# A change to a kernel

A Trainium2 kernel in raw Bass. Each change is traced through the code before it is run; then its result is given, and at the end why.

## The inputs

From the reference program:

~~~python
D_MODEL = 1024
BATCH = 1
SEQ = 512
DEPTH = 1
DEC_BATCH = 8
DEC_SEQ = 8
PAST_LEN = 4096
PAGE_SIZE = 128
N_META = 16
EPS = 1e-6
GLA_HEADS = 4
GLA_DK = 64
GLA_DV = 128
GLA_KW = GLA_HEADS * GLA_DK
GLA_VW = GLA_HEADS * GLA_DV
GLA_RANK = 16
GLA_TAU = 16.0
GLA_CHUNK = 16
SSD_HEADS = 8
SSD_HEADDIM = 64
SSD_INNER = SSD_HEADS * SSD_HEADDIM
SSD_GROUPS = 2
SSD_REP = SSD_HEADS // SSD_GROUPS
SSD_DSTATE = 128
SSD_CONV = 4
SSD_CHUNK = 64
CONV_DIM = SSD_INNER + 2 * SSD_GROUPS * SSD_DSTATE
MIX_WIDTH = GLA_VW + SSD_INNER
PEER_HEADS = 8
PEER_NKEYS = 128
PEER_EXPERTS = PEER_NKEYS * PEER_NKEYS
PEER_QDIM = 128
PEER_TOPK = 16
PEER_BLOCK = 256
IN_SPLITS = (GLA_KW, GLA_KW, GLA_VW, GLA_VW, GLA_RANK, SSD_INNER, CONV_DIM, SSD_HEADS)
IN_WIDTH = GLA_KW + GLA_KW + GLA_VW + GLA_VW + GLA_RANK + SSD_INNER + CONV_DIM + SSD_HEADS
kernel_name = 'hymba_gla_ssd_peer_decoder_step'
~~~

The reference program's inputs, by name, type and shape:

~~~text
x_prompt: float32 [1, 512, 1024]
x_sample: float32 [8, 8, 1024]
state_gla: float32 [1, 8, 4, 64, 128]
state_ssm: float32 [1, 8, 8, 64, 128]
state_conv: float32 [1, 8, 3, 1024]
meta_tokens: float32 [16, 1024]
norm1_w: float32 [1, 1024]
w_in: float32 [1, 1024, 3096]
w_gk2: float32 [1, 16, 256]
b_gk2: float32 [1, 256]
gla_norm_w: float32 [1, 128]
conv_w: float32 [1, 4, 1024]
conv_b: float32 [1, 1024]
dt_bias: float32 [1, 8]
a_log: float32 [1, 8]
d_skip: float32 [1, 8]
ssd_norm_w: float32 [1, 512]
w_out: float32 [1, 1024, 1024]
norm2_w: float32 [1, 1024]
peer_wq: float32 [1, 1024, 1024]
peer_k1: float32 [1, 128, 64]
peer_k2: float32 [1, 128, 64]
peer_u: float32 [1, 16384, 1024]
peer_v: float32 [1, 16384, 1024]
final_norm_w: float32 [1024]
~~~

## The kernel

This version passes the check below. Parts that the changes do not touch are left out, as marked.

~~~python
from contextlib import ExitStack
import numpy as np
import concourse.bass as bass
from concourse import mybir
F32 = mybir.dt.float32
F32R = mybir.dt.float32r
U32 = mybir.dt.uint32
ALU = mybir.AluOpType
ACT = mybir.ActivationFunctionType
AX = mybir.AxisListType
P = 128
D = 1024
KT = D // P
META, SEQ = 16, 512
NPROMPT = META + SEQ
NSEQ, SLEN = 8, 8
T = NPROMPT + NSEQ * SLEN
HALF = T // 2
TILES = 5
EPS = 1e-6
# ... lines 21 to 26 stand in the diff
CT = CONVD // P
PH, NK, QD, TOPK = 8, 128, 128, 16
N_FEAT = 20
N_PROJ = N_FEAT + KT + PH
# ... lines 31 to 34 left out
NE = NK
ROUTE_QUADS = 3
SEGS = 1 + NSEQ
CHUNKS = (TILES - 1) * (P // C) + SEGS
PROMPT_CHUNKS = NPROMPT // C
def rows(i):
    return P if i < TILES - 1 else T - P * (TILES - 1)
def cols(i):
    return slice(P * i, P * i + rows(i))
def seg_cols(r):
# ... lines 45 to 51 stand in the diff
        out[name] = (at, at + n)
        at += n
# ... lines 54 to 60 stand in the diff
    seg_b = np.where(r < META, 0, 1 + (r - META) // SLEN)
    chunk_a = r // C
    le, gt = r[:, None] <= r[None, :], r[:, None] > r[None, :]
    same_a, same_b = chunk_a[:, None] == chunk_a[None, :], seg_b[:, None] == seg_b[None, :]
    parts = {
# ... lines 66 to 68 left out
        "neg_a": np.where(le, 0.0, -1e30), "neg_b": np.where(le & same_b, 0.0, -1e30),
        "col_a": chunk_a[:, None] == np.arange(P // C)[None, :],
# ... lines 71 to 76 stand in the diff
    ap = ap.unsqueeze(axis)
    shape = list(ap.shape)
    shape[axis] = n
    return ap.broadcast_to(shape)
def build(nc, d, o):
    base = ExitStack()
    with base:
        def sem(name):
            return base.enter_context(nc.semaphore(name))
        def sb(stack, name, shape, dt=F32):
            return stack.enter_context(nc.sbuf_tensor(name, shape, dt))
# ... lines 88 to 90 left out
        xc = h
        xn = sb(base, "xn", [P, KT, T])
        ring = sb(base, "ring", [P, 4, D])
# ... lines 94 to 100 stand in the diff
            return cst[0:r, a:b]
        def pp(name):
            a, b = PARAM_AT[name]
            return prm[:, a:b]
        ident, ones = cc("ident"), cc("ones")
        bank = [base.enter_context(nc.psum_tensor(f"bank{n}", [P, 512], F32)) for n in range(8)]
        mix_stack = ExitStack()
# ... lines 108 to 117 stand in the diff
        hist = sb(mix_stack, "hist", [P, CT, NSEQ, CONV - 1])
        tails = sb(mix_stack, "tails", [P, CT, 1 + NSEQ, CONV - 1])
# ... lines 120 to 131 left out
        S = sb(gla, "S", [P, 2, NP, DV])
# ... lines 133 to 141 left out
        wv_sb = Ef[:, 0:KT * GH * DV].rearrange("p (k n) -> p k n", k=KT)
        gsq = Ef[:, 0:GH * T].rearrange("p (h t) -> p h t", h=GH)
        ssd = ExitStack()
# ... lines 145 to 157 stand in the diff
        mix_stack.close()
        rt = ExitStack()
# ... lines 160 to 173 left out
        keys = sb(rt2, "keys", [P, NK])
# ... lines 175 to 190 left out
        G0 = sb(ex, "G0", [P, T, GRP])
        vsp0 = sb(ex, "vsp0", [P, 4, 2, D], F32R)
# ... lines 193 to 200 stand in the diff
        v_loaded = [sem(f"v_loaded{s}") for s in range(4)]
        hid_loaded = [sem(f"hid_loaded{s}") for s in range(8)]
# ... lines 203 to 212 stand in the diff
            sem, ["gk_done", "gk_copied", "gk_step", "gk_ready", "v_done", "v_copied"])
        b_done, b_copied, eb_ready, suf_done, suf_exp, ktok_done, khat_ready, qb_ready = map(
            sem, ["b_done", "b_copied", "eb_ready", "suf_done", "suf_exp", "ktok_done", "khat_ready", "qb_ready"])
        e_arg, e_exp, e_q, e_k, attn_used, attn_done, mt_ready, khm_ready = map(
            sem, ["e_arg", "e_exp", "e_q", "e_k", "attn_used", "attn_done", "mt_ready", "khm_ready"])
        s_zero, local_done, s_updated, inter_done, o_done, o_copied = map(
            sem, ["s_zero", "local_done", "s_updated", "inter_done", "o_done", "o_copied"])
# ... lines 220 to 223 left out
        pre_done, ecb_ready, wx_ready, ncum_ready, z_ready, l_exp, m_ready, ct_ready, xw_ready = map(
            sem, ["pre_done", "ecb_ready", "wx_ready", "ncum_ready", "z_ready", "l_exp", "m_ready", "ct_ready", "xw_ready"])
        y_done, y_copied, hloc_done, h_updated, xwm_ready, yz_ready = map(
            sem, ["y_done", "y_copied", "hloc_done", "h_updated", "xwm_ready", "yz_ready"])
# ... lines 228 to 234 left out
        vhi_ready, vlo_ready, gated, whi_ready, wlo_ready, acc_done, acc_added = map(
# ... lines 236 to 242 left out
        def xtok3(i):
            return xtok[0:rows(i), i, :].rearrange("p (h q) -> p h q", h=SH)
# ... lines 245 to 251 left out
        def wait_proj_evacuated(eng, n):
            m = n - 2
            if m < 0:
                return
            if proj_dst_is_dve(m):
# ... lines 257 to 262 stand in the diff
        block = base.enter_context(nc.Block())
# ... lines 264 to 270 stand in the diff
            sp.dma_start(small[:, :, :], d["wsmall"]).then_inc(small_loaded, 16)
            sp.dma_start(wgk[:, :], d["w_gk2"]).then_inc(small_loaded, 16)
            sp.dma_start(wv_sb, d["wv"]).then_inc(wv_loaded, 16)
            def load_w(n):
                if n >= 4:
                    sp.wait_ge(proj_done, n - 3)
                sp.dma_start(ring[:, n % 4, :], d["wproj"][n]).then_inc(w_loaded[n % 4], 16)
# ... lines 278 to 285 left out
            sp.dma_start(o["gla_p"], S[:, PROMPT_CHUNKS % 2, :, :]).then_inc(stored, 16)
            sp.wait_ge(s_updated, CHUNKS)
            sp.dma_start(Hsm[:, :, :], d["s_ssm"]).then_inc(hsm_loaded, 16)
            sp.dma_start(o["gla_s"], Ssm[:, :, :, :]).then_inc(stored, 16)
            sp.wait_ge(xc_ready, CT)
            sp.dma_start(o["conv_p"], tails[:, :, 0, :]).then_inc(stored, 16)
            for f in range(CT):
                sp.dma_start(o["conv_s"][:, f, :, :], tails[:, f, 1:1 + NSEQ, :]).then_inc(stored, 16)
# ... lines 294 to 309 stand in the diff
            def quad(q, b=None, x=0):
                for j in range(4):
# ... lines 312 to 375 left out
                load_group(g, 0)
                load_group(g + 1, 1)
# ... lines 378 to 432 stand in the diff
                    pe.wait_ge(v_copied, i - 1)
# ... lines 434 to 438 left out
            pe.wait_ge(dtl_copied, 1)
# ... lines 440 to 462 left out
            def attn(u):
# ... lines 464 to 467 left out
                src = E_unit[u % 3][:, 0:rows(i) * C].rearrange("p (t n) -> p t n", t=C)
# ... lines 469 to 480 left out
            for i in range(TILES):
# ... lines 482 to 490 left out
                for c in range(P // C if i < 4 else SEGS):
# ... lines 492 to 512 left out
                    for p in range(NP):
                        src = Ssm[:, c - 1, p, :] if sample else S[:, n % 2, p, :]
# ... lines 515 to 542 left out
            pe.wait_ge(g_normed, 8)
# ... lines 544 to 568 stand in the diff
                if i >= 1:
                    pe.wait_ge(y_copied, i)
                    pe.wait_ge(h_updated, i)
# ... lines 572 to 574 left out
                    pe.wait_ge(hsm_loaded, 16)
# ... lines 576 to 610 stand in the diff
                pe.wait_ge(e_ready, i + 1)
# ... lines 612 to 692 left out
            second(0, 0, first=True)
            second(1, 1)
# ... lines 695 to 701 stand in the diff
            def link(ins):
# ... lines 703 to 729 stand in the diff
            act.wait_ge(dt_step, 2)
# ... lines 731 to 733 left out
            act.activation(tmp[:, 0, :, :], tmp[:, 0, :, :], ACT.Exp, scale=-1.0).then_inc(gk_step, 1)
# ... lines 735 to 786 left out
            act.activation(gsq, mix[:, 0:GH, :], ACT.Square).then_inc(gsq_ready, 1)
            act.wait_ge(gvar_ready, 1)
            act.activation(gstat[:, 0, :], gstat[:, 0, :], ACT.Sqrt).then_inc(groot_ready, 1)
            conv_out(7)
            for i in range(TILES):
                act.wait_ge(tr_done, i + 1)
                act.activation(xtok[0:rows(i), i, :], bank[6][0:rows(i), :], ACT.Copy).then_inc(tr_copied, 1)
# ... lines 794 to 820 stand in the diff
                act.wait_ge(u_loaded[j % 4], (round_ + j // 4 + 1) * 16)
                act.activation(usp[:, j % 2, 0, :], ring[:, j % 4, :], ACT.Copy).then_inc(uhi_ready, 1)
            def quad(q, first=False, b=None, x=0):
                for j in range(4):
# ... lines 825 to 829 left out
                    for y in range(2):
                        ins = act.activation(gl[:, j, y * HALF:(y + 1) * HALF], bank[2 * (j % 2) + y][:, 0:HALF],
# ... lines 832 to 835 left out
            def copy_picks(i):
                act.wait_ge(e_turned, i + 1)
                for x, dst in enumerate((e1T, e2T, gT)):
                    ins = act.activation(dst[:, cols(i)], bank[4][:, x * P:x * P + rows(i)], ACT.Copy)
# ... lines 840 to 886 left out
            for j in range(4):
# ... lines 888 to 894 left out
                for y in range(2):
                    ins = act.activation(gl[:, j, y * HALF:(y + 1) * HALF], bank[2 * (j % 2) + y][:, 0:HALF],
                                         ACT.Gelu_apprx_tanh)
                ins.then_inc(gelu_ready, 1)
                if j < 3:
                    split_v(0, 0, j)
            for j in range(4):
                act.wait_ge(hid_stored[j], 16 * (NE // 4))
            split_quad(1, 1, first=True)
# ... lines 904 to 911 stand in the diff
            def link(ins):
                linked[0] += 1
                ins.then_inc(chain, 1)
                dve.wait_ge(chain, linked[0])
            def norm(m):
# ... lines 917 to 938 stand in the diff
            link(dve.memset(dt[:, 0, :], 0.0))
            norm(0)
# ... lines 941 to 948 stand in the diff
            link(dve.scalar_tensor_tensor(dt[:, 1, :], dt[:, 2, :], -1.0, dt[:, 1, :], ALU.add, ALU.subtract))
            link(dve.tensor_tensor(dt[:, 3, :], dt[:, 3, :], dt[:, 1, :], ALU.subtract))
# ... lines 951 to 953 left out
            for i in range(TILES):
                dve.wait_ge(gk_done, i + 1)
                dve.tensor_copy(gk[0:rows(i), i, :], bank[6 + i % 2][0:rows(i), 0:GH * DK]).then_inc(gk_copied, 1)
# ... lines 957 to 1033 left out
            for i in range(TILES):
                for c in range(P // C if i < 4 else SEGS):
                    a, b = (c * C, c * C + C) if i < 4 else seg_cols(c)
                    last = P * i + b - 1
# ... lines 1038 to 1047 left out
                    for p in range(NP):
                        src = Ssm[:, c - 1, p, :] if sample else S[:, n % 2, p, :]
                        dst = Ssm[:, c - 1, p, :] if sample else S[:, (n + 1) % 2, p, :]
                        ins = dve.scalar_tensor_tensor(dst, src, eb[:, p, last:last + 1], bank[5 - n % 2][:, p * P:p * P + DV],
# ... lines 1052 to 1062 left out
            dve.reciprocal(gstat[:, 1, :], gstat[:, 0, :]).then_inc(grstd_ready, 1)
            dve.wait_ge(gbc_done, 1)
            for hh in range(GH):
                dve.scalar_tensor_tensor(mix[:, hh, 0:512], mix[:, hh, 0:512], pp("gla_w"), bank[hh][:, :], ALU.mult,
                                         ALU.mult).then_inc(g_normed, 1)
                dve.scalar_tensor_tensor(mix[:, hh, 512:T], mix[:, hh, 512:T], pp("gla_w"), bank[5][:, hh * P:hh * P + rows(4)],
                                         ALU.mult, ALU.mult).then_inc(g_normed, 1)
# ... lines 1070 to 1127 stand in the diff
            for k in range(KT):
                n = N_FEAT + k
                dve.wait_ge(proj_done, n + 1)
                for x in range(2):
# ... lines 1132 to 1137 stand in the diff
                vals = rep[0:r, rep_x, 0:n]
                link(dve.max(out[:, 0:8], src))
# ... lines 1140 to 1143 left out
            for i in range(TILES):
                r = rows(i)
                dve.wait_ge(score_copied, 4 * (i + 1))
                for x in range(2 * PH):
                    half, hh = x // PH, x % PH
# ... lines 1149 to 1163 left out
                for x in range(2):
                    rank = f16[0:r, 2 + x, :, :].rearrange("p h k -> p (h k)")
                    link(dve.tensor_tensor(pk, bc(rank, 2, TOPK), bc(cc("iota16", r), 1, PH * TOPK), ALU.is_equal))
                    for hh in range(PH):
                        ins = dve.tensor_tensor(pick[0:r, hh, :, :], pick[0:r, hh, :, :], bc(f16[0:r, x, hh, :], 1, TOPK), ALU.mult)
# ... lines 1169 to 1224 left out
        def _(pool):
# ... lines 1226 to 1233 left out
            def chunk_rows(i):
# ... lines 1235 to 1239 left out
                pool.tensor_tensor(khm[i % 2][0:r, 0:nch, :], bc(khat[0:r, i, :], 1, nch),
                                   bc(cc("col_a" if i < 4 else "col_b", r), 2, GH * DK), ALU.mult).then_inc(khm_ready, 1)
            for i in range(TILES):
                chunk_rows(i)
# ... lines 1244 to 1254 stand in the diff
                pool.wait_ge(xh_ready, k + 1)
                pool.tensor_tensor(xl[:, k, :], xn[:, k, :], xh[:, k, :].bitcast(F32), ALU.subtract).then_inc(xl_ready, 1)
# ... lines 1257 to 1274 left out
def kernel(x_prompt, x_sample, state_gla, state_ssm, state_conv, meta_tokens, norm1_w, w_in, w_gk2, b_gk2, gla_norm_w,
# ... lines 1276 to 1282 left out
    q, k, v, g, f, z, xbc, dtw = (w[:, at[i]:at[i + 1]] for i in range(8))
    per_feature = lambda a: np.asarray(a).reshape(-1, P).T
    params = {
        "norm1": per_feature(norm1_w), "norm2": per_feature(norm2_w), "final": per_feature(final_norm_w),
# ... lines 1287 to 1300 stand in the diff
                                 feature_tiles(np.asarray(w_out)[0]), feature_tiles(np.asarray(peer_wq)[0])]),
        "keys": np.concatenate([np.asarray(peer_k1)[0].T, np.asarray(peer_k2)[0].T]),
# ... lines 1303 to 1329 left out
~~~

## The check

Each version is built for the chip and then run in the instruction-level simulator with its race detector on. The run must end, and the outputs must be finite and agree with the reference within bounds. A version can fail by a data race, a semaphore race, a deadlock, NaN or inf, wrong values, a read of memory that it has not written, or a refusal by the build. The simulator fills memory that was never written with NaN and refuses most reads of bytes that still belong to an earlier tile.

## Change 1, to the kernel above

~~~diff
--- before.py
+++ after.py
@@ -21,6 +21,7 @@
 GH, DK, DV = 4, 64, 128
 NP = GH // 2
 RANK = 16
+DT_ROW = 32
 C = 16
 SH, HD, DS, SG = 8, 64, 128, 2
 CONV, CONVD = 4, 1024
@@ -45,7 +46,7 @@
     return (0, META) if r == 0 else (META + SLEN * (r - 1), META + SLEN * r)
 CONST_PARTS = [("ident", P), ("ones", P), ("incl_a", P), ("incl_b", P), ("suf_a", P), ("suf_b", P),
                ("tincl_a", P), ("tsuf_a", P), ("neg_a", P), ("neg_b", P), ("col_a", P // C), ("col_b", SEGS),
-               ("head2", 2), ("iota", NK), ("iota16", TOPK)]
+               ("head2", 2), ("iota", NK), ("iota16", TOPK), ("eps", 1)]
 def offsets(parts):
     out, at = {}, 0
     for name, n in parts:
@@ -54,7 +55,7 @@
     return out, at
 CONST_AT, CONST_N = offsets(CONST_PARTS)
 PARAM_PARTS = [("norm1", KT), ("norm2", KT), ("final", KT), ("gla_w", 1), ("ssd_w", 4), ("conv_w", CT * CONV),
-               ("conv_b", CT), ("dskip", 4), ("a_log", SH)]
+               ("conv_b", CT), ("dskip", 4), ("a_log", SH), ("dt_bias", SH)]
 PARAM_AT, PARAM_N = offsets(PARAM_PARTS)
 def constants():
     r = np.arange(P)
@@ -71,6 +72,7 @@
         "col_b": seg_b[:, None] == np.arange(SEGS)[None, :],
         "head2": (r // DK)[:, None] == np.arange(2)[None, :],
         "iota": np.tile(np.arange(NK), (P, 1)), "iota16": np.tile(np.arange(TOPK), (P, 1)),
+        "eps": np.full((P, 1), EPS),
     }
     return np.concatenate([np.asarray(parts[n], np.float32) for n, _ in CONST_PARTS], axis=1)
 def bc(ap, axis, n):
@@ -94,7 +96,6 @@
         cst = sb(base, "cst", [P, CONST_N])
         prm = sb(base, "prm", [P, PARAM_N])
         sq = sb(base, "sq", [P, 2, T])
-        stat = sb(base, "stat", [P, 8, TILES])
         gstat = sb(base, "gstat", [P, 2, TILES * GH])
         def cc(name, r=P):
             a, b = CONST_AT[name]
@@ -108,10 +109,10 @@
         mix = sb(mix_stack, "mix", [P, 8, T])
         sg = sb(mix_stack, "sg", [P, 4, T])
         sz = sb(mix_stack, "sz", [P, 4, T])
-        row = sb(mix_stack, "row", [1, GH * DK + SH])
-        small = sb(mix_stack, "small", [P, KT, RANK + SH])
+        row = sb(mix_stack, "row", [1, GH * DK])
+        small = sb(mix_stack, "small", [P, KT, DT_ROW + SH])
         wgk = sb(mix_stack, "wgk", [RANK, GH * DK])
-        fl = sb(mix_stack, "fl", [RANK, T])
+        fl = sb(mix_stack, "fl", [DT_ROW + SH, T])
         dt = sb(mix_stack, "dt", [P, 4, TILES * SH])
         dta = sb(mix_stack, "dta", [P, TILES, SH])
         na = sb(mix_stack, "na", [P, SH])
@@ -145,13 +146,13 @@
         sb(ssd, "E_place", [P, 2, C * P])
         xtok = sb(ssd, "xtok", [P, TILES, SH * HD])
         btok = sb(ssd, "btok", [P, TILES, SG * DS])
-        ecb = sb(ssd, "ecb", [P, SH, P])
-        L = sb(ssd, "L", [P, SH, P])
-        Ct = sb(ssd, "Ct", [P, SH, P])
-        Xd = sb(ssd, "Xd", [P, SH * HD])
-        XW = sb(ssd, "XW", [P, SH * HD])
+        ecb = sb(ssd, "ecb", [P, 2, SH, P])
+        L = sb(ssd, "L", [P, 2, SH, P])
+        Ct = sb(ssd, "Ct", [P, 2, SH, P])
+        Xd = sb(ssd, "Xd", [P, 2, SH * HD])
+        XW = sb(ssd, "XW", [P, 2, SH * HD])
         XWm = sb(ssd, "XWm", [P, 2, SH * HD])
-        cum = sb(ssd, "cum", [P, 3, SH])
+        cum = sb(ssd, "cum", [P, 2, 3, SH])
         H = sb(ssd, "H", [P, 2, SH * HD])
         Hsm = sb(ssd, "Hsm", [P, NSEQ, SH * HD])
         ssd.close()
@@ -193,8 +194,9 @@
         W0 = sb(ex, "W0", [P, 4, 2, T], F32R)
         W, vsp, G = [W0, W1], [vsp0, vsp1], [G0, G1]
         ex.close()
-        x_loaded, const_loaded, small_loaded, wv_loaded, sgla_loaded = map(
-            sem, ["x_loaded", "const_loaded", "small_loaded", "wv_loaded", "sgla_loaded"])
+        x_loaded = [sem(f"x_loaded{k}") for k in range(KT)]
+        const_loaded, small_loaded, wv_loaded, sgla_loaded = map(
+            sem, ["const_loaded", "small_loaded", "wv_loaded", "sgla_loaded"])
         hist_loaded, hsm_loaded, keys_loaded = map(sem, ["hist_loaded", "hsm_loaded", "keys_loaded"])
         w_loaded = [sem(f"w_loaded{s}") for s in range(4)]
         u_loaded = [sem(f"u_loaded{s}") for s in range(4)]
@@ -203,10 +205,9 @@
         hid_stored = [sem(f"hid_stored{s}") for s in range(4)]
         g_loaded = [sem(f"g_loaded{s}") for s in range(2)]
         stored = sem("stored")
+        MIXERS_STORED = 16 * (2 + 1 + CT + 2)
         proj_done, proj_act, proj_dve = map(sem, ["proj_done", "proj_act", "proj_dve"])
-        sq_ready, sq_used, sum_done, var_ready, root_ready, rstd_ready, bc_done, normed = (
-            sem(n) for n in
-            ["sq_ready", "sq_used", "sum_done", "var_ready", "root_ready", "rstd_ready", "bc_done", "normed"])
+        sq_ready, sq_used, root_ready, normed = map(sem, ["sq_ready", "sq_used", "root_ready", "normed"])
         fl_done, fl_copied, dtl_done, dtl_copied, dt_step, dt_ready, a_exp = map(
             sem, ["fl_done", "fl_copied", "dtl_done", "dtl_copied", "dt_step", "dt_ready", "a_exp"])
         gk_done, gk_copied, gk_step, gk_ready, v_done, v_copied = map(
@@ -257,6 +258,9 @@
                 eng.wait_ge(proj_dve, m - N_FEAT + 1)
             else:
                 eng.wait_ge(proj_act, m + 1 - (KT if m >= N_FEAT + KT else 0))
+        ssd_banks, CUM_AT = [(0, 1, 2), (3, 6, 7)], SG * P
+        def state_bank(i, c):
+            return 5 if i < 4 else 6 + c % 2
         norm_src = [(h, KT), (mix, 4), (h, KT), (h, KT)]
         norm_base = [0, KT, KT + 4, 2 * KT + 4]
         norm_par = ["norm1", "ssd_w", "norm2", "final"]
@@ -264,7 +268,7 @@
         @block.sync
         def _(sp):
             for k in range(KT):
-                sp.dma_start(h[:, k, :], d["xT"][:, k, :]).then_inc(x_loaded, 16)
+                sp.dma_start(h[:, k, :], d["xT"][:, k, :]).then_inc(x_loaded[k], 16)
             sp.dma_start(cst[:, :], d["const"]).then_inc(const_loaded, 16)
             sp.dma_start(prm[:, :], d["param"]).then_inc(const_loaded, 16)
             sp.dma_start(row[:, :], d["rows"]).then_inc(small_loaded, 16)
@@ -294,16 +298,17 @@
             sp.wait_ge(y_copied, TILES)
             for k in range(KT):
                 sp.dma_start(h[:, k, :], d["xT"][:, k, :]).then_inc(x_reloaded, 16)
+            for n in range(N_FEAT + 4, N_FEAT + KT + 4):
+                load_w(n)
             sp.wait_ge(h_updated, TILES)
             sp.dma_start(o["ssm_p"], H[:, TILES % 2, :]).then_inc(stored, 16)
             sp.wait_ge(h_updated, TILES + NSEQ)
             sp.dma_start(o["ssm_s"], Hsm[:, :, :]).then_inc(stored, 16)
-            sp.wait_ge(stored, 16 * (2 + 1 + CT + 2))
-            for n in range(N_FEAT + 4, N_PROJ):
+            sp.wait_ge(stored, MIXERS_STORED)
+            sp.wait_ge(proj_done, N_FEAT + KT)
+            sp.dma_start(keys[:, :], d["keys"]).then_inc(keys_loaded, 16)
+            for n in range(N_FEAT + KT + 4, N_PROJ):
                 load_w(n)
-                if n == N_FEAT + KT + 4:
-                    sp.wait_ge(proj_done, N_FEAT + KT)
-                    sp.dma_start(keys[:, :], d["keys"]).then_inc(keys_loaded, 16)
             def load_u(n, j):
                 sp.dma_start(ring[:, j, :], d["u"][bass.ds(n, 1), :, :].rearrange("a p n -> p (a n)")
                              ).then_inc(u_loaded[j], 16)
@@ -378,55 +383,49 @@
             for k in range(KT):
                 sp.wait_ge(normed, norm_base[3] + k + 1)
                 sp.dma_start(o["yT"][:, k, :], xn[:, k, :]).then_inc(stored, 16)
-            sp.wait_ge(stored, 16 * (2 + 1 + CT + 2 + KT))
+            sp.wait_ge(stored, MIXERS_STORED + 16 * KT)
         @block.tensor
         def _(pe):
-            def norm(m):
-                _, n = norm_src[m]
-                for k in range(n):
-                    pe.wait_ge(sq_ready, norm_base[m] + k + 1)
-                    for i in range(TILES):
-                        mm = pe.matmul(bank[4][0:rows(i), i:i + 1], sq[:, k % 2, cols(i)], ones[:, 0:1],
-                                       start=(k == 0 and i == 0), stop=(k == n - 1), skip_group_check=True)
-                    mm.then_inc(sq_used, 1)
-                pe.wait_ge(rstd_ready, m + 1)
-                for i in range(TILES):
-                    out = bank[6][:, cols(i)] if i < 4 else bank[7][:, 0:rows(i)]
-                    mm = pe.matmul(out, stat[0:rows(i), 2 * m + 1, i:i + 1].broadcast_to([rows(i), P]),
-                                   ident[0:rows(i), 0:rows(i)], start=True, stop=True)
-                mm.then_inc(bc_done, 1)
-            def project(n, src, first=0, count=2 * KT):
+            def norm_sum(m, k):
+                pe.wait_ge(sq_ready, norm_base[m] + k + 1)
+                for y in range(2):
+                    mm = pe.matmul(bank[4 + y][:, 0:HALF], ones, sq[:, k % 2, y * HALF:(y + 1) * HALF],
+                                   start=(k == 0), stop=(k == norm_src[m][1] - 1))
+                mm.then_inc(sq_used, 1)
+            def project(n, src, first=0, count=2 * KT, norm=None):
                 if first == 0:
                     pe.wait_ge(w_loaded[n % 4], 16 * (n // 4 + 1))
                     wait_proj_evacuated(pe, n)
                 for m in range(first, first + count):
                     x, k = m // KT, m % KT
+                    if norm is not None and x == 0:
+                        pe.wait_ge(normed, norm_base[norm] + k + 1)
                     mm = pe.matmul(bank[2 * (n % 2) + x][:, 0:HALF], ring[:, n % 4, k * P:(k + 1) * P],
                                    src[:, k, x * HALF:(x + 1) * HALF], start=(k == 0), stop=(k == KT - 1))
                 if first + count == 2 * KT:
                     mm.then_inc(proj_done, 1)
             pe.wait_ge(const_loaded, 32)
-            norm(0)
-            pe.wait_ge(normed, norm_base[0] + KT)
+            for k in range(KT):
+                norm_sum(0, k)
             pe.wait_ge(small_loaded, 48)
             for x in range(2):
                 for k in range(KT):
-                    mm = pe.matmul(bank[x][0:RANK, 0:HALF], small[:, k, 0:RANK], xn[:, k, x * HALF:(x + 1) * HALF],
+                    if x == 0:
+                        pe.wait_ge(normed, norm_base[0] + k + 1)
+                    mm = pe.matmul(bank[x][0:DT_ROW + SH, 0:HALF], small[:, k, :], xn[:, k, x * HALF:(x + 1) * HALF],
                                    start=(k == 0), stop=(k == KT - 1))
             mm.then_inc(fl_done, 1)
-            for i in range(TILES):
-                out = bank[5][0:rows(i), SH * i:SH * i + SH]
-                for k in range(KT):
-                    pe.matmul(out, xn[:, k, cols(i)], small[:, k, RANK:RANK + SH], start=(k == 0), stop=False)
-                mm = pe.matmul(out, ones[0:1, 0:rows(i)], row[0:1, GH * DK:GH * DK + SH], start=False, stop=True)
+            pe.wait_ge(fl_copied, 2)
+            for i in range(TILES):
+                mm = pe.matmul(bank[5][0:rows(i), SH * i:SH * i + SH], fl[DT_ROW:DT_ROW + SH, cols(i)],
+                               ident[DT_ROW:DT_ROW + SH, DT_ROW:DT_ROW + SH], start=True, stop=True)
             mm.then_inc(dtl_done, 1)
-            pe.wait_ge(fl_copied, 2)
             for i in range(TILES):
                 out = bank[6 + i % 2][0:rows(i), 0:GH * DK]
                 if i >= 2:
                     pe.wait_ge(gk_copied, i - 1)
-                pe.matmul(out, fl[:, cols(i)], wgk[:, :], start=True, stop=False)
-                pe.matmul(out, ones[0:1, 0:rows(i)], row[0:1, 0:GH * DK], start=False, stop=True).then_inc(gk_done, 1)
+                pe.matmul(out, fl[0:RANK, cols(i)], wgk[:, :], start=True, stop=False)
+                pe.matmul(out, ones[0:1, 0:rows(i)], row[0:1, :], start=False, stop=True).then_inc(gk_done, 1)
             pe.wait_ge(wv_loaded, 16)
             for i in range(TILES):
                 if i >= 2:
@@ -544,25 +543,40 @@
             pe.wait_ge(xc_ready, CT)
             pe.wait_ge(dt_ready, 1)
             pe.wait_ge(tr_copied, 2 * TILES)
-            for i in range(TILES):
+            def pre(i):
                 r = rows(i)
                 incl = cc("tincl_a" if i < 4 else "incl_b", r)[:, 0:r]
                 suf = cc("tsuf_a" if i < 4 else "suf_b", r)[:, 0:r]
-                if i >= 1:
-                    pe.wait_ge(z_ready, i)
-                    pe.wait_ge(ecb_ready, i)
-                    pe.wait_ge(wx_ready, i)
-                    pe.wait_ge(ncum_ready, i)
-                    pe.wait_ge(m_ready, i)
+                b = ssd_banks[i % 2]
+                if i >= 2:
+                    pe.wait_ge(ecb_ready, i - 1)
+                    pe.wait_ge(wx_ready, i - 1)
+                    pe.wait_ge(m_ready, i - 1)
                 for hh in range(SH):
-                    pe.matmul(bank[hh // 4][:, (hh % 4) * P:(hh % 4) * P + r],
+                    pe.matmul(bank[b[hh // 4]][:, (hh % 4) * P:(hh % 4) * P + r],
                               dta[0:r, i, hh:hh + 1].broadcast_to([r, P]), incl, start=True, stop=True)
-                pe.matmul(bank[3][0:r, 0:SH], incl, dta[0:r, i, :], start=True, stop=True)
-                pe.matmul(bank[3][0:r, SH:2 * SH], suf, dta[0:r, i, :], start=True, stop=True)
                 for g in range(SG):
-                    mm = pe.matmul(bank[2][0:r, g * P:g * P + r], xc[:, 4 + g, cols(i)], xc[:, 6 + g, cols(i)],
-                                   start=True, stop=True)
-                mm.then_inc(pre_done, 1)
+                    pe.matmul(bank[b[2]][0:r, g * P:g * P + r], xc[:, 4 + g, cols(i)], xc[:, 6 + g, cols(i)],
+                              start=True, stop=True)
+                pe.matmul(bank[b[2]][0:r, CUM_AT:CUM_AT + SH], incl, dta[0:r, i, :], start=True, stop=True)
+                pe.matmul(bank[b[2]][0:r, CUM_AT + SH:CUM_AT + 2 * SH], suf, dta[0:r, i, :], start=True, stop=True
+                          ).then_inc(pre_done, 1)
+            def to_state(i, c):
+                r = rows(i)
+                if i == 4:
+                    pe.wait_ge(xwm_ready, c + 1)
+                    if c >= 2:
+                        pe.wait_ge(h_updated, i + c - 1)
+                src = XW[0:r, i % 2, :] if i < 4 else XWm[0:r, c % 2, :]
+                for g in range(SG):
+                    mm = pe.matmul(bank[state_bank(i, c)][:, g * 256:(g + 1) * 256], btok[0:r, i, g * DS:(g + 1) * DS],
+                                   src[:, g * 256:(g + 1) * 256], start=True, stop=True)
+                mm.then_inc(hloc_done, 1)
+            pre(0)
+            for i in range(TILES):
+                r = rows(i)
+                if i < 4:
+                    pre(i + 1)
                 pe.wait_ge(m_ready, i + 1)
                 pe.wait_ge(ct_ready, i + 1)
                 pe.wait_ge(xw_ready, i + 1)
@@ -576,35 +590,33 @@
                 for hh in range(SH):
                     q = (hh % 2) * HD
                     out = bank[4][q:q + HD, (hh // 2) * P:(hh // 2) * P + r]
-                    pe.matmul(out, Xd[0:r, hh * HD:(hh + 1) * HD], L[0:r, hh, 0:r], start=True, stop=(i == 4))
+                    pe.matmul(out, Xd[0:r, i % 2, hh * HD:(hh + 1) * HD], L[0:r, i % 2, hh, 0:r], start=True, stop=(i == 4))
                     if i < 4:
-                        mm = pe.matmul(out, H[:, i % 2, hh * HD:(hh + 1) * HD], Ct[:, hh, :], start=False, stop=True)
+                        mm = pe.matmul(out, H[:, i % 2, hh * HD:(hh + 1) * HD], Ct[:, i % 2, hh, :], start=False, stop=True)
                     else:
                         for c in range(SEGS):
                             a, b = seg_cols(c)
                             src = H[:, i % 2, hh * HD:(hh + 1) * HD] if c == 0 else Hsm[:, c - 1, hh * HD:(hh + 1) * HD]
-                            mm = pe.matmul(out[:, a:b], src, Ct[:, hh, a:b], start=False, stop=True,
+                            mm = pe.matmul(out[:, a:b], src, Ct[:, i % 2, hh, a:b], start=False, stop=True,
                                            skip_group_check=True)
                 mm.then_inc(y_done, 1)
-                for c in range(1 if i < 4 else SEGS):
-                    if i == 4:
-                        pe.wait_ge(xwm_ready, c + 1)
-                        if c >= 3:
-                            pe.wait_ge(h_updated, i + c - 2)
-                    src = XW[0:r, :] if i < 4 else XWm[0:r, c % 2, :]
-                    for g in range(SG):
-                        mm = pe.matmul(bank[5 + (i + c) % 3][:, g * 256:(g + 1) * 256], btok[0:r, i, g * DS:(g + 1) * DS],
-                                       src[:, g * 256:(g + 1) * 256], start=True, stop=True)
-                    mm.then_inc(hloc_done, 1)
-            pe.wait_ge(h_updated, TILES + NSEQ)
-            norm(1)
+                if i < 4:
+                    to_state(i, 0)
+            pe.wait_ge(y_copied, TILES)
+            for k in range(4):
+                norm_sum(1, k)
             pe.wait_ge(normed, norm_base[1] + 4)
-            for n in range(N_FEAT, N_FEAT + KT):
-                project(n, mix)
-            norm(2)
-            pe.wait_ge(normed, norm_base[2] + KT)
+            for k in range(KT):
+                if k >= 2:
+                    norm_sum(2, k - 2)
+                project(N_FEAT + k, mix)
+                if k == 0:
+                    to_state(4, 0)
+                to_state(4, k + 1)
+            norm_sum(2, KT - 2)
+            norm_sum(2, KT - 1)
             for n in range(N_FEAT + KT, N_PROJ):
-                project(n, xn)
+                project(n, xn, norm=(2 if n == N_FEAT + KT else None))
             pe.wait_ge(proj_act, N_PROJ - KT)
             pe.wait_ge(keys_loaded, 16)
             def turn_picks(i):
@@ -695,7 +707,9 @@
             with pe.Fori(1, NE // 8) as pair:
                 second(pair * 2, 0)
                 second(pair * 2 + 1, 1)
-            norm(3)
+            pe.wait_ge(acc_added, NE // 4 * KT - 3)
+            for k in range(KT):
+                norm_sum(3, k)
         @block.scalar
         def _(act):
             linked = [0]
@@ -703,27 +717,29 @@
                 linked[0] += 1
                 ins.then_inc(achain, 1)
                 act.wait_ge(achain, linked[0])
-            def norm(m):
+            def norm(m, ready):
                 src, n = norm_src[m]
                 off = 4 if m == 1 else 0
                 for k in range(n):
+                    ready(k)
                     if k >= 2:
                         act.wait_ge(sq_used, norm_base[m] + k - 1)
                     act.activation(sq[:, k % 2, :], src[:, off + k, :], ACT.Square).then_inc(sq_ready, 1)
-                act.wait_ge(var_ready, m + 1)
-                act.activation(stat[:, 2 * m, 0:TILES], stat[:, 2 * m, 0:TILES], ACT.Sqrt).then_inc(root_ready, 1)
+                act.wait_ge(sq_used, norm_base[m] + n)
+                for y in range(2):
+                    act.activation(sq[:, 0, y * HALF:(y + 1) * HALF], bank[4 + y][:, 0:HALF], ACT.Sqrt,
+                                   scale=1.0 / (n * P), bias=cc("eps")).then_inc(root_ready, 1)
             def from_pair(n, dst, func=ACT.Copy, scale=1.0):
                 act.wait_ge(proj_done, n + 1)
                 for x in range(2):
                     ins = act.activation(dst[:, x * HALF:(x + 1) * HALF], bank[2 * (n % 2) + x][:, 0:HALF], func, scale=scale)
                 ins.then_inc(proj_act, 1)
-            act.wait_ge(x_loaded, 16 * KT)
-            norm(0)
             act.wait_ge(const_loaded, 32)
+            norm(0, lambda k: act.wait_ge(x_loaded[k], 16))
             act.activation(na[:, :], pp("a_log"), ACT.Exp).then_inc(a_exp, 1)
             act.wait_ge(fl_done, 1)
             for x in range(2):
-                act.activation(fl[:, x * HALF:(x + 1) * HALF], bank[x][0:RANK, 0:HALF], ACT.Copy).then_inc(fl_copied, 1)
+                act.activation(fl[:, x * HALF:(x + 1) * HALF], bank[x][0:DT_ROW + SH, 0:HALF], ACT.Copy).then_inc(fl_copied, 1)
             act.wait_ge(dtl_copied, 1)
             link(act.activation(dt[:, 1, :], dt[:, 0, :], ACT.Abs))
             act.activation(dt[:, 1, :], dt[:, 1, :], ACT.Exp, scale=-1.0).then_inc(dt_step, 1)
@@ -794,27 +810,28 @@
                 act.activation(btok[0:rows(i), i, :], bank[7][0:rows(i), 0:256], ACT.Copy).then_inc(tr_copied, 1)
             for i in range(TILES):
                 r = rows(i)
+                b = ssd_banks[i % 2]
                 act.wait_ge(z_ready, i + 1)
                 act.wait_ge(ncum_ready, i + 1)
-                if i >= 1:
-                    act.wait_ge(ct_ready, i)
-                    act.wait_ge(h_updated, i)
-                    act.wait_ge(xw_ready, i)
+                if i >= 2:
+                    act.wait_ge(ct_ready, i - 1)
+                    act.wait_ge(h_updated, i - 1)
+                    act.wait_ge(xw_ready, i - 1)
                 for g in range(2):
-                    ins = act.activation(ecb[:, 4 * g:4 * g + 4, 0:r],
-                                         bank[g][:, :].rearrange("p (h t) -> p h t", h=4)[:, :, 0:r], ACT.Exp)
+                    ins = act.activation(ecb[:, i % 2, 4 * g:4 * g + 4, 0:r],
+                                         bank[b[g]][:, :].rearrange("p (h t) -> p h t", h=4)[:, :, 0:r], ACT.Exp)
                 ins.then_inc(ecb_ready, 1)
-                act.activation(cum[0:r, 1, :], bank[3][0:r, SH:2 * SH], ACT.Exp).then_inc(wx_ready, 1)
+                act.activation(cum[0:r, i % 2, 1, :], bank[b[2]][0:r, CUM_AT + SH:CUM_AT + 2 * SH], ACT.Exp).then_inc(wx_ready, 1)
                 for hh in range(SH):
-                    ins = act.activation(L[0:r, hh, 0:r], L[0:r, hh, 0:r], ACT.Exp, bias=cum[0:r, 0, hh:hh + 1])
+                    ins = act.activation(L[0:r, i % 2, hh, 0:r], L[0:r, i % 2, hh, 0:r], ACT.Exp,
+                                         bias=cum[0:r, i % 2, 0, hh:hh + 1])
                 ins.then_inc(l_exp, 1)
-            act.wait_ge(yz_ready, 4)
-            norm(1)
-            act.wait_ge(proj_dve, KT)
-            norm(2)
+            norm(1, lambda k: act.wait_ge(yz_ready, k + 1))
+            norm(2, lambda k: act.wait_ge(proj_dve, k + 1))
             for k in range(KT):
                 act.wait_ge(normed, norm_base[2] + k + 1)
                 act.activation(xh[:, k, :], xn[:, k, :], ACT.Copy).then_inc(xh_ready, 1)
+            act.wait_ge(stored, MIXERS_STORED)
             for n in range(N_FEAT + KT, N_PROJ):
                 from_pair(n, qh[:, n - N_FEAT - KT, :])
             def split_u(n, j, round_):
@@ -904,8 +921,7 @@
             with act.Fori(1, NE // 8) as pair:
                 split_quad(pair * 2, 0)
                 split_quad(pair * 2 + 1, 1)
-            act.wait_ge(acc_added, NE // 4 * KT)
-            norm(3)
+            norm(3, lambda k: act.wait_ge(acc_added, NE // 4 * KT - KT + k + 1))
         @block.vector
         def _(dve):
             linked = [0]
@@ -917,22 +933,14 @@
                 src, n = norm_src[m]
                 off = 4 if m == 1 else 0
                 dst = mix if m == 1 else xn
-                link(dve.memset(stat[:, 2 * m, 0:TILES], 1.0))
-                dve.wait_ge(sq_used, norm_base[m] + n)
-                s = 1.0 / (n * P)
-                dve.tensor_scalar(stat[:, 2 * m, 0:4], bank[4][:, 0:4], s, EPS, ALU.mult, ALU.add)
-                dve.tensor_scalar(stat[0:rows(4), 2 * m, 4:5], bank[4][0:rows(4), 4:5], s, EPS, ALU.mult, ALU.add
-                                  ).then_inc(var_ready, 1)
-                dve.wait_ge(root_ready, m + 1)
-                dve.reciprocal(stat[:, 2 * m + 1, 0:TILES], stat[:, 2 * m, 0:TILES]).then_inc(rstd_ready, 1)
-                dve.wait_ge(bc_done, m + 1)
+                for y in range(2):
+                    dve.wait_ge(root_ready, 2 * m + y + 1)
+                    rstd = sq[:, 0, y * HALF:(y + 1) * HALF]
+                    link(dve.reciprocal(rstd, rstd))
                 w = pp(norm_par[m])
                 for k in range(n):
-                    dve.scalar_tensor_tensor(dst[:, off + k, 0:512], src[:, off + k, 0:512], w[:, k:k + 1], bank[6][:, :],
-                                             ALU.mult, ALU.mult)
-                    dve.scalar_tensor_tensor(dst[:, off + k, 512:T], src[:, off + k, 512:T], w[:, k:k + 1],
-                                             bank[7][:, 0:T - 512], ALU.mult, ALU.mult).then_inc(normed, 1)
-            dve.wait_ge(x_loaded, 16 * KT)
+                    dve.scalar_tensor_tensor(dst[:, off + k, :], src[:, off + k, :], w[:, k:k + 1], sq[:, 0, :],
+                                             ALU.mult, ALU.mult).then_inc(normed, 1)
             dve.wait_ge(const_loaded, 32)
             dve.memset(S[:, 0, :, :], 0.0).then_inc(s_zero, 1)
             dve.memset(gk[:, TILES - 1, :], 0.0)
@@ -941,8 +949,10 @@
             dve.wait_ge(a_exp, 1)
             link(dve.tensor_scalar(na[:, :], na[:, :], -1.0, None, ALU.mult))
             dve.wait_ge(dtl_done, 1)
-            dve.tensor_copy(dt[:, 0, 0:4 * SH], bank[5][:, 0:4 * SH])
-            dve.tensor_copy(dt[0:rows(4), 0, 4 * SH:5 * SH], bank[5][0:rows(4), 4 * SH:5 * SH]).then_inc(dtl_copied, 1)
+            dve.tensor_tensor(dt[:, 0, 0:4 * SH].rearrange("p (i h) -> p i h", h=SH),
+                              bank[5][:, 0:4 * SH].rearrange("p (i h) -> p i h", h=SH), bc(pp("dt_bias"), 1, 4), ALU.add)
+            dve.tensor_tensor(dt[0:rows(4), 0, 4 * SH:5 * SH], bank[5][0:rows(4), 4 * SH:5 * SH], pp("dt_bias")[0:rows(4), :],
+                              ALU.add).then_inc(dtl_copied, 1)
             dve.wait_ge(dt_step, 1)
             dve.tensor_scalar(dt[:, 2, :], dt[:, 1, :], 1.0, None, ALU.add).then_inc(dt_step, 1)
             dve.wait_ge(dt_step, 3)
@@ -1070,58 +1080,75 @@
                 dve.wait_ge(g_normed, 2 * hh + 2)
                 dve.tensor_tensor(mix[:, hh, :], mix[:, hh, :], sg[:, hh, :], ALU.mult).then_inc(g_mixed, 1)
             dve.memset(H[:, 0, :], 0.0).then_inc(s_zero, 1)
-            for i in range(TILES):
+            def decays(i):
                 r = rows(i)
                 neg = cc("neg_a" if i < 4 else "neg_b", r)[:, 0:r]
+                b = ssd_banks[i % 2]
                 dve.wait_ge(pre_done, i + 1)
-                if i >= 1:
-                    dve.wait_ge(y_done, i)
-                    dve.wait_ge(l_exp, i)
-                dve.tensor_scalar(cum[0:r, 0, :], bank[3][0:r, 0:SH], -1.0, None, ALU.mult).then_inc(ncum_ready, 1)
+                if i >= 2:
+                    dve.wait_ge(y_done, i - 1)
+                    dve.wait_ge(l_exp, i - 1)
+                dve.tensor_scalar(cum[0:r, i % 2, 0, :], bank[b[2]][0:r, CUM_AT:CUM_AT + SH], -1.0, None, ALU.mult
+                                  ).then_inc(ncum_ready, 1)
                 for g in range(2):
-                    ins = dve.tensor_tensor(L[0:r, 4 * g:4 * g + 4, 0:r],
-                                            bank[g][0:r, :].rearrange("p (h t) -> p h t", h=4)[:, :, 0:r], bc(neg, 1, 4), ALU.add)
+                    ins = dve.tensor_tensor(L[0:r, i % 2, 4 * g:4 * g + 4, 0:r],
+                                            bank[b[g]][0:r, :].rearrange("p (h t) -> p h t", h=4)[:, :, 0:r], bc(neg, 1, 4),
+                                            ALU.add)
                 ins.then_inc(z_ready, 1)
+            def weighted_x(i):
+                r = rows(i)
                 dti = dt[0:r, 0, SH * i:SH * i + SH]
-                dve.tensor_tensor(Xd[0:r, :].rearrange("p (h q) -> p h q", h=SH), xtok3(i), bc(dti, 2, HD), ALU.mult)
+                dve.tensor_tensor(Xd[0:r, i % 2, :].rearrange("p (h q) -> p h q", h=SH), xtok3(i), bc(dti, 2, HD), ALU.mult)
                 dve.wait_ge(wx_ready, i + 1)
-                link(dve.tensor_tensor(cum[0:r, 2, :], cum[0:r, 1, :], dti, ALU.mult))
-                if i >= 1:
-                    dve.wait_ge(hloc_done, i)
-                dve.tensor_tensor(XW[0:r, :].rearrange("p (h q) -> p h q", h=SH), xtok3(i), bc(cum[0:r, 2, :], 2, HD),
-                                  ALU.mult).then_inc(xw_ready, 1)
+                link(dve.tensor_tensor(cum[0:r, i % 2, 2, :], cum[0:r, i % 2, 1, :], dti, ALU.mult))
+                if i >= 2:
+                    dve.wait_ge(hloc_done, i - 1)
+                dve.tensor_tensor(XW[0:r, i % 2, :].rearrange("p (h q) -> p h q", h=SH), xtok3(i),
+                                  bc(cum[0:r, i % 2, 2, :], 2, HD), ALU.mult).then_inc(xw_ready, 1)
+            def mixing(i):
+                r = rows(i)
                 dve.wait_ge(l_exp, i + 1)
                 for g in range(SG):
-                    ins = dve.tensor_tensor(L[0:r, 4 * g:4 * g + 4, 0:r], L[0:r, 4 * g:4 * g + 4, 0:r],
-                                            bc(bank[2][0:r, g * P:g * P + r], 1, 4), ALU.mult)
+                    ins = dve.tensor_tensor(L[0:r, i % 2, 4 * g:4 * g + 4, 0:r], L[0:r, i % 2, 4 * g:4 * g + 4, 0:r],
+                                            bc(bank[ssd_banks[i % 2][2]][0:r, g * P:g * P + r], 1, 4), ALU.mult)
                 ins.then_inc(m_ready, 1)
-                if i == 4:
-                    dve.wait_ge(xw_ready, i + 1)
-                    for c in range(2):
-                        dve.tensor_scalar(XWm[0:r, c % 2, :], XW[0:r, :], cc("col_b", r)[:, c:c + 1], None, ALU.mult
-                                          ).then_inc(xwm_ready, 1)
+            def segment_rows(c):
+                r = rows(4)
+                dve.tensor_scalar(XWm[0:r, c % 2, :], XW[0:r, 0, :], cc("col_b", r)[:, c:c + 1], None, ALU.mult
+                                  ).then_inc(xwm_ready, 1)
+            def new_state(i, c):
+                last = rows(i) - 1 if i < 4 else seg_cols(c)[1] - 1
+                dve.wait_ge(hloc_done, i + c + 1)
+                src, dst = (H[:, i % 2, :], H[:, (i + 1) % 2, :]) if c == 0 else (Hsm[:, c - 1, :],) * 2
+                if c == 0 and i >= 1:
+                    dve.wait_ge(h_updated, i)
+                dec = bc(ecb[:, i % 2, :, last], 2, HD)
+                link(dve.tensor_tensor(dst.rearrange("p (h q) -> p h q", h=SH), src.rearrange("p (h q) -> p h q", h=SH),
+                                       dec, ALU.mult))
+                dve.tensor_tensor(dst, dst, bank[state_bank(i, c)][:, :], ALU.add).then_inc(h_updated, 1)
+            decays(0)
+            weighted_x(0)
+            for i in range(TILES):
+                r = rows(i)
+                if i < 4:
+                    decays(i + 1)
+                mixing(i)
+                if i < 4:
+                    weighted_x(i + 1)
                 dve.wait_ge(y_done, i + 1)
                 ds = pp("dskip")
                 for j in range(4):
                     ins = dve.scalar_tensor_tensor(mix[:, 4 + j, cols(i)], xc[:, j, cols(i)], ds[:, j:j + 1],
                                                    bank[4][:, j * P:j * P + r], ALU.mult, ALU.add)
                 ins.then_inc(y_copied, 1)
-                for c in range(1 if i < 4 else SEGS):
-                    last = r - 1 if i < 4 else seg_cols(c)[1] - 1
-                    dve.wait_ge(hloc_done, i + c + 1)
-                    src, dst = (H[:, i % 2, :], H[:, (i + 1) % 2, :]) if c == 0 else (Hsm[:, c - 1, :],) * 2
-                    if c == 0 and i >= 1:
-                        dve.wait_ge(h_updated, i)
-                    dec = bc(ecb[:, :, last], 2, HD)
-                    link(dve.tensor_tensor(dst.rearrange("p (h q) -> p h q", h=SH), src.rearrange("p (h q) -> p h q", h=SH),
-                                           dec, ALU.mult))
-                    dve.tensor_tensor(dst, dst, bank[5 + (i + c) % 3][:, :], ALU.add).then_inc(h_updated, 1)
-                    if i == 4 and c + 2 < SEGS:
-                        dve.tensor_scalar(XWm[0:r, c % 2, :], XW[0:r, :], cc("col_b", r)[:, c + 2:c + 3], None, ALU.mult
-                                          ).then_inc(xwm_ready, 1)
+                if i < 4:
+                    new_state(i, 0)
             dve.wait_ge(y_copied, TILES)
             for j in range(4):
                 dve.tensor_tensor(mix[:, 4 + j, :], mix[:, 4 + j, :], sz[:, j, :], ALU.mult).then_inc(yz_ready, 1)
+            dve.wait_ge(xw_ready, TILES)
+            segment_rows(0)
+            segment_rows(1)
             dve.wait_ge(yz_ready, 4)
             norm(1)
             dve.wait_ge(x_reloaded, 16 * KT)
@@ -1132,6 +1159,10 @@
                     ins = dve.tensor_tensor(h[:, k, x * HALF:(x + 1) * HALF], h[:, k, x * HALF:(x + 1) * HALF],
                                             bank[2 * (n % 2) + x][:, 0:HALF], ALU.add)
                 ins.then_inc(proj_dve, 1)
+                new_state(4, k)
+                if k + 2 < SEGS:
+                    segment_rows(k + 2)
+            new_state(4, SEGS - 1)
             dve.wait_ge(proj_dve, KT)
             norm(2)
             def top16(out, idx, src, r, n, rep_x):
@@ -1244,11 +1275,11 @@
             for i in range(TILES):
                 r = rows(i)
                 pool.wait_ge(ecb_ready, i + 1)
-                if i >= 1:
-                    pool.wait_ge(y_done, i)
+                if i >= 2:
+                    pool.wait_ge(y_done, i - 1)
                 pool.wait_ge(xc_ready, CT)
                 for g in range(SG):
-                    ins = pool.tensor_tensor(Ct[:, 4 * g:4 * g + 4, 0:r], ecb[:, 4 * g:4 * g + 4, 0:r],
+                    ins = pool.tensor_tensor(Ct[:, i % 2, 4 * g:4 * g + 4, 0:r], ecb[:, i % 2, 4 * g:4 * g + 4, 0:r],
                                              bc(xc[:, 6 + g, cols(i)], 1, 4), ALU.mult)
                 ins.then_inc(ct_ready, 1)
             for k in range(KT):
@@ -1287,14 +1318,14 @@
         "gla_w": per_feature(gla_norm_w), "ssd_w": per_feature(ssd_norm_w),
         "conv_w": np.asarray(conv_w)[0].reshape(CONV, CT, P).transpose(2, 1, 0).reshape(P, CT * CONV),
         "conv_b": per_feature(conv_b), "dskip": per_feature(np.repeat(np.asarray(d_skip)[0], HD)),
-        "a_log": np.tile(np.asarray(a_log), (P, 1)),
+        "a_log": np.tile(np.asarray(a_log), (P, 1)), "dt_bias": np.tile(np.asarray(dt_bias), (P, 1)),
     }
     ins = {
         "xT": x.reshape(T, KT, P).transpose(2, 1, 0),
         "const": constants(),
         "param": np.concatenate([params[n] for n, _ in PARAM_PARTS], axis=1),
-        "rows": np.concatenate([np.asarray(b_gk2), np.asarray(dt_bias)], axis=1),
-        "wsmall": np.concatenate([f, dtw], axis=1).reshape(KT, P, RANK + SH).transpose(1, 0, 2),
+        "rows": np.asarray(b_gk2),
+        "wsmall": np.concatenate([f, np.zeros((D, DT_ROW - RANK), np.float32), dtw], axis=1).reshape(KT, P, DT_ROW + SH).transpose(1, 0, 2),
         "w_gk2": np.asarray(w_gk2)[0],
         "wv": v.reshape(KT, P, GH * DV).transpose(1, 0, 2),
         "wproj": np.concatenate([feature_tiles(np.concatenate([q, k, g, z, xbc], axis=1)),
~~~

### Trace

1. The hunks, in order.
- Constants: `DT_ROW = 32`, const `eps`, param `dt_bias`.
- SBUF: `stat` removed; `row` [1,256]; `small` [P,8,40]; `fl` [40,T]; `ecb, L, Ct, Xd, XW, cum` doubled.
- Semaphores: `x_loaded[k]`; four norm semaphores removed; `MIXERS_STORED` = 208.
- `ssd_banks` (0,1,2)/(3,6,7), `CUM_AT` 256, `state_bank` 5, or 6 + c%2.
- SP: loads 24..31 moved before the ssm stores; `keys` load moved.
- PE: `norm_sum` on banks 4, 5; dt through `fl[32:40]`; `pre`, `to_state`; tile 4 states interleaved with `project`.
- ACT: `norm` takes Sqrt from banks 4, 5 into `sq[:,0]`; wait on `stored`.
- DVE: reciprocal in place; `dt_bias` add; `decays`, `weighted_x`, `mixing`, `segment_rows`, `new_state`.
- Pool: `Ct` by parity. Host: new layouts.

2. Norm 0 (T=592, HALF=296). The ones matmul leaves the column sums on all 128 partitions; 296 fp32 fit a bank. Sqrt writes `sq[:,0]` after `act.wait_ge(sq_used, norm_base[m] + n)`, so PE has read both slots. DVE waits `root_ready` 1, 2 and links each reciprocal. DVE lost its `x_loaded` wait, but `root_ready` follows every `x_loaded[k]` wait on ACT. `cc("eps")` is read after `act.wait_ge(const_loaded, 32)`.

3. Does the next Square overwrite `sq[:,0]` while DVE still reads it as rstd? Norm 1 Squares wait `yz_ready`, long after norm 0. Norm 2 waits `proj_dve` 1, which follows project 20, itself after `pe.wait_ge(normed, norm_base[1] + 4)`. Norm 3 comes after the ACT loop waiting `normed` for norm 2. The slot is free each time.

4. dt path. `fl[32:40]` and `ident[32:40,32:40]` both start at partition 32; output [r,8] is the transpose. Bank 5 was read by the norm 0 Sqrt, and the write follows `fl_copied` 2, which lies behind `normed`. Five `start=True` matmuls in one bank only clear bits and nothing accumulates. The DVE add has one PSUM input, with shapes [128,4,8] and [80,8]. The Trainium skill, "PSUM — Partial Sum Buffer", allows one PSUM tensor input on VectorE.

5. Space: the ssd stack grows by 3×4096 + 2×2048 + 96 bytes, about 16.1 KiB per partition. The total cannot be formed, as lines 120 to 131 and 133 to 141, among others, are left out.

6. Reuse of `ssd_banks` in `pre(i)`. `pre(1)` writes 3, 6, 7 after `tr_copied` 10. For i=2, `ecb_ready`, `wx_ready`, `m_ready` ≥1 cover the ACT reads and `mixing(0)`. The dropped `z_ready` and `ncum_ready` waits are carried: `mixing(0)` waits `l_exp` 1, which follows ACT's waits on both. For i=4 the counts are ≥3, tile 2, banks 0 to 2. Covered.

7. Are ACT and DVE together on one bank? ACT reads b[0], b[1], b[2] of tile i after `z_ready` and `ncum_ready`. `mixing(i)` reads b[2] after `l_exp` i+1; the `cum[...,1,:]` activation reading b[2] is issued earlier on ACT, and `weighted_x(i)` already waited `wx_ready` i+1 before `mixing(i)` in DVE order. Separated.

8. Deadlock search. DVE order: decays0, weighted0, decays1, mixing0, weighted1, y0, state0, decays2. PE order: pre0, pre1, y0, state0, pre2. `weighted_x(1)` needs ACT tile 1, which has no i≥2 waits. ACT tile 2 needs `h_updated` 1, given before decays2. `weighted_x(2)` needs `hloc_done` 1, already given. `weighted_x(4)` needs ACT tile 4, needing `h_updated` 3, given in trip 2. No cycle.

9. Parity buffers. `decays(i)` writes `L` after `y_done` i−1 (tile i−2). `Xd` in `weighted_x(i)` follows `decays(i)`, so the same wait covers it. `cum[...,1]` is rewritten by ACT after `xw_ready` i−1. `ecb` is rewritten after `ct_ready` and `h_updated` i−1. Bank 5: `to_state(i,0)` follows `pe.wait_ge(h_updated, i)`, which is the read of tile i−1.

10. Norm 1 on PE lost `h_updated` 9 and gained `y_copied` 5. Bank 4 is closed by that wait; bank 5's last reader `new_state(3,0)` is closed by `h_updated` 4 at trip 4. Projects 20, 21 write banks 0 to 3; their SSD readers are covered by `m_ready` 5, and ACT's by `normed` after norm 1.

11. Tile 4 states. `to_state(4,0)` writes bank 6 and `to_state(4,1)` bank 7, last read for tile 3. For c=2, `h_updated` ≥5 is `new_state(4,0)`, the reader of bank 6. c=8 waits 11, which is `new_state(4,6)`. `segment_rows(k+2)` rewrites `XWm[k%2]` after `hloc_done` 4+k+1, the PE read of segment k. `XW[...,0]` is tile 4's parity, after `xw_ready` 5. Trip k on PE needs DVE trips k−2 (`proj_dve` k−1, ACT Square k−2) and k−1 (`xwm_ready` k+2); DVE trip k needs `proj_done` 21+k and `hloc_done` 5+k, both issued by PE trip k or earlier. It advances. Totals: `h_updated` 4+9 = 13 = `TILES + NSEQ`.

12. `Hsm` is read by the tile 4 y matmuls and updated by DVE after `y_done` 5. Norm 2 reads `h[:,k]` on ACT after `proj_dve` k+1; DVE writes `xn`. `Hsm` and `H` remain live until the stores. If `xn` or the rt buffers alias them, the writers matter: `xn` is in `base`, so it does not. `xc = h`: the reload waits `y_copied` 5 as before; pool's `xc` read for tile 4 is covered through `ct_ready` 5.

13. Aliasing after `mix_stack.close()`. ACT writes `xh[:,k]` after only `normed` base+k+1, and pool writes `xl` after `xh_ready`; `act.wait_ge(stored, MIXERS_STORED)` comes after the `xh` loop. Before the change, loads 24 and up waited `stored` 208, so projects 24 to 27, norm 2, `xh` and `xl` all followed the stores of `H` and `Hsm`. Now loads 24..31 precede that wait, so nothing printed orders `xh` and `xl` writes after the `ssm_p`/`ssm_s` stores. Whether `xh` and `xl` overlap `H` and `Hsm` depends on their allocation, in lines left out. `xh` and `xl` take 18,944 bytes each; `mix` (8T), `sg` and `sz` (4T each) at the start of the freed region total exactly 37,888 bytes. An overlap cannot be shown from the printed lines.

14. SP order: `load_w(31)` waits `proj_done` 28 before the ssm stores; PE reaches project 27 without any store. `keys` and `qh` are written after `stored` 208. Loads 32..35 follow; project 28 uses load 28, already issued. The wait at 208 equals all increments issued before the `yT` stores, so it is unambiguous.

15. Norm 3. PE waits `acc_added` 256−3 = 253 before writing banks 4, 5, while ACT waits 249+k per column. The constant 253 fits accumulator banks whose last users of 4 and 5 finish by 253; the bank assignment and the order of `acc_added` against k are left out.

16. Weighing. No printed line gives a certain fault. The open places are the unordered `xh`/`xl` writes against the state stores (step 13), the norm 3 counts and the space total, each resting on omitted lines. The riskiest visible new access is `to_state(4,c)` rewriting banks 6 and 7, closed by `pe.wait_ge(h_updated, i + c - 1)`. The forecast is a pass, with a data race the likeliest alternative.

Verdict before the run: it passes the check (chance of passing: 57 in 100).

### Result

The version passed the check.

## Why change 1 passed

A near version deadlocked:

~~~text
DeadlockException: Deadlock detected!
simulate(): machine quiescent with 64 timeline(s) still parked — deadlock:
  core 0 I-11697: parked on SemWait { wait: SyncWait { sync_type: semaphore, id: 143, ant_name: Some("proj_act"), wait_mode: sem_ge_imm, wait_value: Some(2), wait_reg: None }, receive_overhead_ns: 8 }
  core 0 I-72: parked on SemWait { wait: SyncWait { sync_type: semaphore, id: 142, ant_name: Some("proj_done"), wait_mode: sem_ge_imm, wait_value: Some(1), wait_reg: None }, receive_overhead_ns: 0 }
[cut]
~~~

From that version to this one:

~~~diff
--- before.py
+++ after.py
@@ -418,4 +418,8 @@
             pe.wait_ge(fl_copied, 2)
             for i in range(TILES):
+                mm = pe.matmul(bank[5][0:rows(i), SH * i:SH * i + SH], fl[DT_ROW:DT_ROW + SH, cols(i)],
+                               ident[DT_ROW:DT_ROW + SH, DT_ROW:DT_ROW + SH], start=True, stop=True)
+            mm.then_inc(dtl_done, 1)
+            for i in range(TILES):
                 out = bank[6 + i % 2][0:rows(i), 0:GH * DK]
                 if i >= 2:
@@ -423,8 +427,4 @@
                 pe.matmul(out, fl[0:RANK, cols(i)], wgk[:, :], start=True, stop=False)
                 pe.matmul(out, ones[0:1, 0:rows(i)], row[0:1, :], start=False, stop=True).then_inc(gk_done, 1)
-            for i in range(TILES):
-                mm = pe.matmul(bank[5][0:rows(i), SH * i:SH * i + SH], fl[DT_ROW:DT_ROW + SH, cols(i)],
-                               ident[DT_ROW:DT_ROW + SH, DT_ROW:DT_ROW + SH], start=True, stop=True)
-            mm.then_inc(dtl_done, 1)
             pe.wait_ge(wv_loaded, 16)
             for i in range(TILES):
~~~

The delicate place is the order of PE's work after `pe.wait_ge(fl_copied, 2)`. The change derives dt from `fl[DT_ROW:DT_ROW + SH]`, so the bank 5 matmuls moved behind that wait, next to the gk loop. DVE runs `dve.wait_ge(dtl_done, 1)` before its loop that increments `gk_copied`. PE's gk loop stops at i = 2 on `pe.wait_ge(gk_copied, i - 1)`, a count of 1. The rule comes from the code: each engine passes its waits in program order, so `mm.then_inc(dtl_done, 1)` must be issued before that stop. This version issues it before the gk loop.

The near version put the dt loop after the gk loop. PE then waits for `gk_copied` 1, DVE waits for `dtl_done` 1, and neither advances. The printed message does not name this pair; it shows likely victims: I-72 on `proj_done` 1, which fits `load_w(4)` (`n - 3` = 1), and I-11697 on `proj_act` 2. Both need projections that PE likely never reached. The kernel before the change also incremented `dtl_done` ahead of the gk loop. The cycle is plain semaphore waits, so it would likely hang a chip too (not run). The pass settles nothing about the chip.

The trace in hindsight. The forecast was right, but the trace never tested the `dtl_done`/`gk_copied` order: step 4 checked the dt path's banks and shapes, and step 8 searched only the SSD loop. Steps 6 to 11 closed the bank reuse and the parity reuse of `L`, `Xd`, `cum[...,1]` and `ecb`. Step 13 holds against the printed lines for the `ssm_p`/`ssm_s` stores; its sums recount (18,944; 37,888 bytes), though the `xh`/`xl` shapes are left out. Step 10 is false in one count: the wait that PE lost before norm 1 was `pe.wait_ge(h_updated, TILES + NSEQ)`, which is 13, not 9; the rest of the step does not depend on it. Steps 5, 13 and 15 rested on left-out lines; the pass settles space, the alias and the 253 count for the simulator.

To carry over. When a matmul group is moved along PE's program in raw Bass, list the consumer engine's waits in program order and check that each is incremented before any PE wait that depends on that consumer's later increments.
